# A change to a kernel

A Trainium2 kernel in Tile. Each change is traced through the code before it is run; then its result is given, and at the end why.

## The inputs

From the reference program:

~~~python
D_MODEL = 1024
BATCH = 1
SEQ = 2048
DEPTH = 1
HEAD_DIM = 64
N_Q_HEADS = 8
N_KV_HEADS = 2
Q_PER_KV = N_Q_HEADS // N_KV_HEADS
ATTN_WIDTH = N_Q_HEADS * HEAD_DIM
KV_WIDTH = N_KV_HEADS * HEAD_DIM
WINDOW = 128
ATTN_BLOCK = 128
ROPE_THETA = 10000.0
SSM_HEADS = 8
SSM_HEAD_DIM = 64
SSM_WIDTH = SSM_HEADS * SSM_HEAD_DIM
SSM_GROUPS = 2
HEADS_PER_GROUP = SSM_HEADS // SSM_GROUPS
D_STATE = 128
CONV_WIDTH = 4
CHUNK = 128
CONV_CH = SSM_WIDTH + 2 * SSM_GROUPS * D_STATE
MIX_WIDTH = ATTN_WIDTH + SSM_WIDTH
IN_PROJ = ATTN_WIDTH + 2 * KV_WIDTH + SSM_WIDTH + CONV_CH + SSM_HEADS
D_FF = -(-8 * D_MODEL // (3 * 256)) * 256
N_MOD = 6
EPS = 1e-6
kernel_name = "hymba_swa_sink_ssd_adaln_layer"
~~~

The reference program's inputs, by name, type and shape:

~~~text
x: float32 [1, 2048, 1024]
c: float32 [1, 1024]
positions: int32 [1, 2048]
w_ada: float32 [1, 1024, 6144]
b_ada: float32 [1, 6144]
norm1_w: float32 [1, 1024]
w_in: float32 [1, 1024, 2312]
conv_w: float32 [1, 4, 1024]
conv_b: float32 [1, 1024]
dt_bias: float32 [1, 8]
a_log: float32 [1, 8]
d_skip: float32 [1, 8]
attn_sinks: float32 [1, 8]
ssm_norm_w: float32 [1, 512]
w_out: float32 [1, 1024, 1024]
norm2_w: float32 [1, 1024]
w_gate_up: float32 [1, 1024, 5632]
w_down: float32 [1, 2816, 1024]
final_norm_w: float32 [1024]
~~~

## The kernel

This version passes the check below. Parts that the changes do not touch are left out, as marked.

~~~python
import math
from contextlib import ExitStack, nullcontext
from itertools import chain
import numpy as np
import concourse.bass as bass
import concourse.tile as tile
from concourse import mybir
from concourse.masks import make_identity
from concourse._compat import with_exitstack
F32 = mybir.dt.float32
F32R = mybir.dt.float32r
I32 = mybir.dt.int32
AF = mybir.ActivationFunctionType
ALU = mybir.AluOpType
P = 128
S = 2048
D = 1024
KT = D // P
T = 512
NB = S // T
NT = T // P
FF = 2816
NF = FF // P
KP = NF // 2
# ... lines 25 to 38 left out
def hymba_layer(ctx, tc, xT, xtok, pos, wada, wadk, vecs, rows, wq, wkv, wz, wx, wo, wgu, wd, outT):
    nc = tc.nc
    cst = ctx.enter_context(tc.tile_pool(name="cst", bufs=1))
    wt = ctx.enter_context(tc.tile_pool(name="wt", bufs=1))
    fw = ctx.enter_context(tc.tile_pool(name="fw", bufs=1))
    mixing, projecting, widening = ExitStack(), ExitStack(), ExitStack()
    sb = mixing.enter_context(tc.tile_pool(name="mix", bufs=1, side="right"))
    xp = widening.enter_context(tc.tile_pool(name="mxp", bufs=1))
    ip = projecting.enter_context(tc.tile_pool(name="inp", bufs=1, side="right"))
    pp = ctx.enter_context(tc.tile_pool(name="pp", bufs=1, space=bass.MemoryType.PSUM))
    dr = ctx.enter_context(tc.tile_pool(name="dr", bufs=1, space=bass.MemoryType.DRAM))
    def big(tag, bufs, dt=F32, pool=sb):
        return pool.tile([P, T], dt, name=tag, tag=tag, bufs=bufs)
    def pair(tag, bufs, dt=F32R, pool=sb):
# ... lines 53 to 55 left out
        return pp.tile([P, T], F32, name=tag, tag=tag, bufs=bufs)
    def dense():
        return bank("d", 4)
    def side_bank(i):
        return bank(("am", "at", "sm", "st")[i], 1)
    def tmp():
        return big("t", TMP, pool=fw)
    def sums(pool=fw):
        return big("acc", 1, pool=pool)
    class tiles:
# ... lines 66 to 71 left out
        def m4(self):
            return self.pool.tile([P, 2, T], F32R, name="m4", tag="m4", bufs=self.n4)
    common, extra = tiles(sb, M1, M2, M4), tiles(xp, 3, 9, 4)
    def norm_bank():
        return dense()
    def small(shape, name, bufs=2, dt=F32, pool=sb):
        return pool.tile(shape, dt, name=name, tag=name, bufs=bufs)
    def const(shape, name, dt=F32, pool=sb):
        return pool.tile(shape, dt, name=name, tag=name, bufs=1)
    vec = const([P, 124], "vec", pool=cst)
    nc.sync.dma_start(vec, vecs)
    posi = const([P, S // P], "posi", I32, pool=ip)
    nc.sync.dma_start(posi, pos)
    row = const([P, 32], "row")
# ... lines 86 to 89 left out
    ident = const([P, P], "ident", pool=cst)
    make_identity(nc, ident)
    ones = const([P, P], "ones", pool=cst)
    nc.gpsimd.memset(ones, 1.0)
    invf = const([P, HALF], "invf", pool=ip)
# ... lines 95 to 97 left out
    upper = const([P, P], "upper")
    nc.gpsimd.affine_select(out=upper, in_=ones, pattern=[[1, P]], compare_op=ALU.is_ge, fill=0.0,
                            base=0, channel_multiplier=-1)
    later_f = big("s", 3, pool=fw)[:, 0:P]
    nc.gpsimd.affine_select(out=later_f, in_=ones, pattern=[[-1, P]], compare_op=ALU.is_ge, fill=0.0,
                            base=-1, channel_multiplier=1)
    later_r = const([P, P], "later_r", F32R)
    nc.vector.tensor_copy(later_r, later_f)
    later = later_r.bitcast(F32)
    amask = const([P, 3 * P], "amask")
    nc.gpsimd.memset(amask, 0.0)
    for before in (amask[:, 0:P], amask[:, 2 * P:3 * P]):
        nc.gpsimd.affine_select(out=before, in_=before, pattern=[[1, P]], compare_op=ALU.is_ge, fill=NEG, base=-1,
# ... lines 111 to 113 left out
    halo = const([P, 8, 3], "halo", pool=ip)
    nc.gpsimd.memset(halo, 0.0)
    csil = const([P, D], "csil", pool=ip)
    def silu_rows():
        for i in range(2):
            dg, bk = tmp(), side_bank(i)
            for j in range(4):
                nc.vector.tensor_scalar(dg[:, j * P:(j + 1) * P], ident, ccol[:, 4 * i + j:4 * i + j + 1], 0.0,
                                        ALU.mult, ALU.add)
            nc.tensor.matmul(bk, ones, dg, start=True, stop=True)
            nc.scalar.copy(csil[:, i * T:(i + 1) * T], bk)
    def silu_columns():
        th = tmp()[:, 0:KT]
        nc.scalar.activation(th, ccol, AF.Tanh, scale=0.5)
        nc.vector.scalar_tensor_tensor(ccol, th, 1.0, ccol, ALU.add, ALU.mult)
    mod = const([P, 48], "mod", pool=cst)
# ... lines 130 to 133 left out
    def ada_loads(batch, ws):
        for w, src in zip(ws, wadk[batch]):
            nc.sync.dma_start(w.rearrange("p h t -> p (h t)"), src)
# ... lines 137 to 140 left out
    def ada_columns(out, turned, d):
        line = tmp()[0:1, :]
        nc.scalar.copy(line, out[0:1, :])
        for j in range(4):
            nc.tensor.matmul(turned[:, 2 * j:2 * j + 2], line[:, j * P:(j + 1) * P], ones[0:1, 0:2], start=True, stop=True)
        got = turned[:, 0:8].rearrange("p (j k) -> p j k", k=2)[:, :, 0]
# ... lines 147 to 155 stand in the diff
        with behind(mybir.EngineType.SP):
            for w, hs in zip(ws, halves):
                nc.sync.dma_start(w, wada[i, :, hs])
        for _ in range(2):
            yield
        m, pt = mod[:, i:i + 1], small([P, 1], "part", 1, pool=ip)
        with behind(mybir.EngineType.DVE):
            for w, hs, src, dst in zip(ws, halves, (b_ada[:, i:i + 1], pt), (pt, m)):
                nc.vector.tensor_tensor_reduce(w, w, csil[:, hs], 0.5, src, ALU.mult, ALU.add, dst)
        yield
    dsh = const([P, 4], "dsh", pool=cst)
    scl1 = const([P, 8], "scl1", pool=ip)
    scl2 = const([P, 8], "scl2", pool=cst)
    sh1, gate1, sh2, gate2 = (mod[:, i * 8:(i + 1) * 8] for i in (0, 2, 3, 5))
    cos = const([P, S // P, HALF], "cos", pool=ip)
    sin = const([P, S // P, HALF], "sin", pool=ip)
    posf = const([P, S // P], "posf", pool=ip)
    def rope_angles(lo, hi):
# ... lines 174 to 181 left out
        for dst, turn in ((sin, 0.0), (cos, 0.25)):
# ... lines 183 to 185 left out
            nc.vector.tensor_scalar(k, k, ROUND, turn, ALU.subtract, ALU.subtract)
# ... lines 187 to 190 left out
            angles.append((dst[:, lo:hi, :].rearrange("p t j -> p (t j)"), r))
# ... lines 192 to 195 left out
    def rsqrt(y, ms, n, eng=nc.vector, tag="rsq", pool=cst):
# ... lines 197 to 200 left out
        if eng is nc.gpsimd:
            eng.tensor_scalar(xh, ms, -0.5, 0.0, ALU.mult, ALU.add)
            for _ in range(3):
                eng.tensor_tensor(a, y, y, ALU.mult)
                eng.tensor_tensor(b, a, xh, ALU.mult)
                eng.tensor_scalar(a, b, 1.0, 1.5, ALU.mult, ALU.add)
                eng.tensor_tensor(y, a, y, ALU.mult)
            return
        for _ in range(3):
# ... lines 210 to 213 left out
    def weight(src, n, key, store, fresh=False):
        two = wt.tile([P, 2, 528], F32R, name="w", tag="w", bufs=SPLIT)
        hi, lo = two[:, 0, :n], two[:, 1, :n]
# ... lines 217 to 220 left out
        nc.sync.dma_start(raw[:, :n], src)
        nc.scalar.activation(hi, raw[:, :n], AF.Copy)
        nc.vector.tensor_tensor(lo, raw[:, :n], hi.bitcast(F32), ALU.subtract)
        if store:
            split_d[key] = dr.tile([P, 2, n], F32, name="w_" + "_".join(str(k) for k in key))
            nc.sync.dma_start(split_d[key], two[:, :, :n].bitcast(F32))
        return hi, lo
    def mm3(out, ahi, alo, bhi, blo, first, last):
        nc.tensor.matmul(out, ahi, bhi, start=first, stop=False)
        nc.tensor.matmul(out, ahi, blo, start=False, stop=False)
        mm3.last = nc.tensor.matmul(out, alo, bhi, start=False, stop=last)
    def square_into(acc, x, first, eng=nc.gpsimd, tmp=tmp):
        if first:
            nc.scalar.activation(acc, x, AF.Square)
        else:
            sq = tmp()[:, 0:x.shape[1]]
            nc.scalar.activation(sq, x, AF.Square)
            eng.tensor_tensor(acc, acc, sq, ALU.add)
    def rstd(acc, eng=nc.vector, st=None):
        st, n = norm_bank() if st is None else st, acc.shape[1] // P
        for t in range(n):
            nc.tensor.matmul(st[:, 2 * t:2 * t + 2], acc[:, t * P:(t + 1) * P], ones[:, 0:2], start=True, stop=True)
        return root_of(st, n, eng)
    def root_of(st, n, eng=nc.vector):
        ms = small([P, NT], "ms", 1, pool=cst)[:, 0:n]
        return root_of_sum(ms, n, eng, st[:, 0:2 * n].rearrange("p (t k) -> p t k", k=2)[:, :, 0])
    def root_of_sum(ms, n, eng=nc.vector, total=None):
        nc.vector.tensor_scalar(ms, ms if total is None else total, 1.0 / D, EPS, ALU.mult, ALU.add)
        y = small([P, NT], "rstd", 5, pool=cst)[:, 0:n]
        rsqrt(y, ms, n, eng)
        return y
    def quick_root(st, n, pool):
# ... lines 253 to 255 left out
                                ALU.mult, ALU.add)
        nc.scalar.activation(root, ms, AF.Sqrt)
        nc.vector.reciprocal(y, root)
        nc.vector.tensor_tensor(a, y, y, ALU.mult)
# ... lines 260 to 271 stand in the diff
        hi, lo = into
        nc.scalar.activation(hi, x, AF.Identity, bias=shift)
        nc.vector.scalar_tensor_tensor(lo, x, shift, hi.bitcast(F32), ALU.add, ALU.subtract)
        return hi, lo
    def load_x(b, d):
        x = tmp()
        load_x.last = nc.sync.dma_start(x, xT[b, d])
# ... lines 279 to 286 left out
    def norm1(b, h):
        ss = small([P, 2, NT], "ssq", 1, pool=ip)
        for t in range(NT):
            for i in range(2):
                x = tmp()
                nc.sync.dma_start(x, xtok[b * NT + t, i])
                nc.scalar.activation(x, x, AF.Square, accum_out=ss[:, i, t:t + 1])
        yield
# ... lines 295 to 303 stand in the diff
            for d, x in zip(ds, xs):
                h.append(modulated(x, bc, scl1[:, d:d + 1], sh1[:, d:d + 1], operand()))
            yield
    q_d = [dr.tile([P, T], F32, name=f"q{t}") for t in range(S // P)]
    z_d = [dr.tile([P, T], F32, name=f"z{t}") for t in range(S // P)]
    kv_d = [dr.tile([P, 2 * P], F32, name=f"kv{t}") for t in range(S // P)]
    xs_d = [dr.tile([8, P, T], F32, name=f"xs{b}") for b in range(NB)]
# ... lines 311 to 313 left out
    def rope(dst, src, heads, gt, eng=nc.gpsimd):
        s4 = src.rearrange("p (h two j) -> p h two j", two=2, j=HALF)
# ... lines 316 to 323 left out
        for i, op in ((0, ALU.subtract), (1, ALU.add)):
            eng.tensor_tensor(d4[:, :, i, :], d4[:, :, i, :], t4[:, :, i, :], op)
    def tokens(b, h, name, srcs, n, toks, bank_of=lambda i: dense()):
        per = 2 if n == 256 else 1
        banks = [bank_of(i) for i in range(len(toks) // per)]
        plan = [(i, t, banks[i // per][:, i % per * n:i % per * n + n]) for i, t in enumerate(toks)]
        for kp in range(KT // 2):
            whi, wlo = weight(srcs[kp], 2 * n, (name, kp), b == (0 if name[0] == "z" else 1) and toks[-1] == NT - 1)
            for e in range(2):
                k, cs = 2 * kp + e, slice(e * n, (e + 1) * n)
                for i, t, out in plan:
                    ts = slice(t * P, (t + 1) * P)
                    mm3(out, h[k][0][:, ts], h[k][1][:, ts], whi[:, cs], wlo[:, cs],
# ... lines 337 to 339 left out
        return [(t, out) for _, t, out in plan]
# ... lines 341 to 346 left out
    def two_parts(b, h, name, src, done):
        store, banks = b == (0 if name == "z" else 1), [None, None]
        for kh in range(2):
            for part in range(2):
# ... lines 351 to 353 left out
                for kp in (2 * kh, 2 * kh + 1):
                    whi, wlo = weight(src[part][kp], 512, (f"{name}{part}", kp), store)
                    for e in range(2):
                        k, cs = 2 * kp + e, slice(e * 256, (e + 1) * 256)
                        for t, out in enumerate(outs):
                            ts = slice(t * P, (t + 1) * P)
                            mm3(out, h[k][0][:, ts], h[k][1][:, ts], whi[:, cs], wlo[:, cs],
# ... lines 361 to 363 left out
                if kh:
                    for t, out in enumerate(outs):
                        done(part, t, out)
                yield
    def first_columns(h):
        dt_of[0] = small([P, NT, 8], "dt", 3)
        qb, kb = [dense(), dense(), side_bank(2), side_bank(3)], [dense(), dense()]
        for k in range(KT):
            ws, e, ends = first_ws[k // 2], k % 2, (k == 0, k == KT - 1)
            cs, kvs = slice(e * 256, e * 256 + 256), slice(e * 264, e * 264 + 264)
            for t in range(NT):
                ts = slice(t * P, (t + 1) * P)
                for c in range(2):
                    mm3(qb[t][:, c * 256:c * 256 + 256], h[k][0][:, ts], h[k][1][:, ts], ws[c][0][:, cs], ws[c][1][:, cs],
                        ends[0] and c == 0, ends[1] and c == 1)
            for t in range(2):
                ts = slice(t * P, (t + 1) * P)
                mm3(kb[t][:, 0:264], h[k][0][:, ts], h[k][1][:, ts], ws[2][0][:, kvs], ws[2][1][:, kvs], *ends)
            yield
        for t, ps in enumerate(kb):
            key_value(0, t, ps, nc.vector)
        for t, ps in enumerate(qb):
# ... lines 386 to 388 left out
    def key_value(b, t, ps, eng=nc.gpsimd):
        kv = staged()
        rope(kv[:, 0:P], ps[:, 0:P], 2, b * NT + t, eng)
        nc.scalar.copy(kv[:, P:2 * P], ps[:, P:2 * P])
        nc.vector.tensor_tensor(dt_of[b][:, t, :], ps[:, 2 * P:2 * P + 8], dt_bias, ALU.add)
        nc.sync.dma_start(kv_d[b * NT + t], kv)
    def keys_values(b, h, halves=(0, 1), bank_of=lambda i: dense()):
        if b and 0 in halves:
            dt_of[b] = small([P, NT, 8], "dt", 3)
        for half in halves:
            for t, ps in (yield from tokens(b, h, "kv", wkv, 264, (2 * half, 2 * half + 1), bank_of)):
# ... lines 400 to 409 stand in the diff
                    k = 4 * half + i
                    ws = slice(i * P, (i + 1) * P)
                    mm3(ps, whi[:, ws], wlo[:, ws], h[k][0], h[k][1], k == 0, k == KT - 1)
            cin = small([P, T + 3], "cin", 2, pool=ip)
            nc.gpsimd.tensor_copy(cin[:, 0:3], halo[:, c, :])
            nc.scalar.copy(cin[:, 3:T + 3], ps)
            nc.gpsimd.tensor_copy(halo[:, c, :], cin[:, T:T + 3])
            cv, th, o = big("s", 3, pool=fw), big("s", 3, pool=fw), big("sx", 2, pool=ip)
            nc.scalar.activation(cv, cin[:, 0:T], AF.Identity, scale=conv_w[:, c, 0:1], bias=conv_b[:, c:c + 1])
            nc.scalar.activation(th, cin[:, 1:1 + T], AF.Copy, scale=conv_w[:, c, 1:2])
# ... lines 420 to 428 stand in the diff
            z, th = staged(), big("s", 3, pool=fw)[:, 0:256]
            nc.scalar.activation(th, ps, AF.Tanh, scale=0.5)
            nc.vector.scalar_tensor_tensor(z, th, 1.0, ps, ALU.add, ALU.mult)
            nc.sync.dma_start(z_d[b * NT + t][:, part * 256:part * 256 + 256], z)
        yield from two_parts(b, h, "z", wz, gate)
    spill = [dr.tile([8, P, T], F32, name=f"mix{b}") for b in range(NB)]
    mid = [dr.tile([8, P, T], F32, name=f"mid{b}") for b in range(NB)]
# ... lines 436 to 442 stand in the diff
        u, r, s2, po, av = (scr[:, i * NT * 8:(i + 1) * NT * 8] for i in range(5))
        dt, a = small([P, NT, 8], "dtv", 1), av.rearrange("p (t h) -> p t h", h=8)
        dtf, af = dt.rearrange("p t h -> p (t h)"), a.rearrange("p t h -> p (t h)")
        nc.vector.scalar_tensor_tensor(u, x32, -1.0, x32, ALU.mult, ALU.max)
        nc.scalar.activation(u, u, AF.Exp, scale=-1.0)
# ... lines 448 to 451 left out
        nc.vector.tensor_scalar(po, s2, 1.0 / 17, None, ALU.mult)
        for n in (15, 13, 11, 9, 7, 5, 3):
            nc.vector.scalar_tensor_tensor(po, po, 1.0 / n, s2, ALU.add, ALU.mult)
        nc.vector.scalar_tensor_tensor(po, po, 1.0, u, ALU.add, ALU.mult)
        nc.vector.tensor_scalar(u, x32, 0.0, None, ALU.max)
        nc.vector.scalar_tensor_tensor(dtf, po, 2.0, u, ALU.mult, ALU.add)
# ... lines 458 to 461 left out
        nc.vector.tensor_tensor(alo, a, ahi.bitcast(F32), ALU.subtract)
        yield
        ps = bank("st", 1)
        nc.tensor.matmul(ps[:, 0:32], upper, af, start=True, stop=True)
        nc.tensor.matmul(ps[:, 32:64], later, af, start=True, stop=True)
        nc.tensor.matmul(ps[:, 64:96], ones, af, start=True, stop=True)
# ... lines 468 to 472 left out
    def by_head(x):
        return x.rearrange("p (h d) -> p h d", d=64)
    def attentions(b, m):
        late = []
# ... lines 477 to 484 stand in the diff
                if half == 0:
                    got["out"] = m.m2()
                values(got["out"], pT, slots, half)
                if half:
# ... lines 489 to 492 left out
        def load(t):
            q, kv = m.m2(), m.m1()
            nc.sync.dma_start(kv, kv_d[b * NT + t])
            nc.sync.dma_start(q, q_d[b * NT + t])
            return q, kv
        held, nxt = None, load(0)
        yield
        for t in range(NT):
            gt, (q, kv) = b * NT + t, nxt
            slot = gt % 2
            slots = [0] if gt == 0 else [0, 1]
            mask = amask[:, P:2 * P] if gt == 0 else amask[:, (1 - slot) * P:(3 - slot) * P]
            ps = bank("am", 1)
            nc.tensor.transpose(ps[:, 0:P], kv[:, 0:P], ident)
            nc.scalar.copy(k_ring[:, 0, slot, :], ps[:, 0:P])
            nc.vector.tensor_tensor(k_ring[:, 1, slot, :], ps[:, 0:P], k_ring[:, 0, slot, :].bitcast(F32), ALU.subtract)
            ps = bank("at", 1)
            for j in range(4):
                nc.tensor.transpose(ps[:, j * P:(j + 1) * P], q[:, j * P:(j + 1) * P], ident)
            qT = m.m4()
            qhi, qlo = qT[:, 0, :], qT[:, 1, :]
            nc.scalar.activation(qhi, ps, AF.Copy, scale=0.125)
            nc.vector.scalar_tensor_tensor(qlo, ps, 0.125, qhi.bitcast(F32), ALU.mult, ALU.subtract)
# ... lines 516 to 518 left out
            for pair_of in range(2):
                sms.extend(scores(m, st, qhi, qlo, slots, mask, pair_of))
                probabilities(st, sms, slots, pair_of)
                if pair_of and t + 1 < NT:
                    nxt = load(t + 1)
                yield
                if held:
                    yield from held(pair_of)
            load_values(kv, slot)
            held = values_of(sms, slots, t)
# ... lines 529 to 537 stand in the diff
        mask = mask.rearrange("p (s k) -> p s k", k=P)
        banks = [bank("am", 1), bank("at", 1)]
        for e in range(2):
            js = slice((2 * pair_of + e) * P, (2 * pair_of + e + 1) * P)
            for n, (q, h) in enumerate(((qhi, 0), (qhi, 1), (qlo, 0))):
                for r in range(2):
                    rs = slice(r * 64, (r + 1) * 64)
                    nc.tensor.matmul(banks[r][:, 2 * e * P:(2 * e + ns) * P], q[rs, js],
                                     k_ring[rs, h, 0:ns, :].rearrange("p s k -> p (s k)"), start=e == 0 and n == 0,
                                     stop=e == 1 and n == 2, skip_group_check=True)
        sms = []
        for e in range(2):
            sm = m.m2().rearrange("p (r s k) -> p r s k", r=2, k=P)
            for r in range(2):
                i = 2 * (2 * pair_of + e) + r
                sc = banks[r][:, 2 * e * P:(2 * e + ns) * P].rearrange("p (s k) -> p s k", k=P)
                nc.vector.tensor_tensor_reduce(sm[:, r, 0:ns, :], sc, mask, 1.0, sinks[:, i:i + 1],
                                               ALU.add, ALU.max, mx[:, i:i + 1])
            sms.append(sm)
        return sms
    def probabilities(st, sms, slots, pair_of):
        heads = range(4 * pair_of, 4 * pair_of + 4)
        mx, nm, den, es = (st[:, i, 4 * pair_of:4 * pair_of + 4] for i in range(4))
        ns = len(slots)
        nc.vector.tensor_scalar(nm, mx, -1.0, None, ALU.mult)
        nc.vector.tensor_tensor(es, sinks[:, 4 * pair_of:4 * pair_of + 4], nm, ALU.add)
        for e, i in enumerate(heads):
            sm = sms[i // 2][:, i % 2, 0:ns, :]
# ... lines 566 to 569 left out
        for e, i in enumerate(heads):
            sm = sms[i // 2][:, i % 2, 0:ns, :]
            nc.scalar.activation(sm, sm, AF.Copy, scale=den[:, e:e + 1])
    def transposed(sm, pT, ns, at):
        ps = bank(("am", "at")[at], 1)
        for s in range(ns):
# ... lines 576 to 592 stand in the diff
            xl = m.m4().bitcast(F32).rearrange("p h t -> p (h t)").rearrange("p (c t) -> p c t", c=8)
            z, ts = m.m2(), slice(t * P, (t + 1) * P)
            nc.sync.dma_start(xl, xs_d[b][:, :, ts].rearrange("c p t -> p c t"))
            nc.sync.dma_start(z, z_d[b * NT + t])
            return [xl[:, c, :] for c in range(8)], z
        nxt = load(0)
# ... lines 599 to 602 left out
        def factors(t, g):
            hs, u = slice(4 * g, 4 * g + 4), m.m4()
# ... lines 605 to 610 left out
        def decays(u, cbt):
            sg = bank("sm", 1)
            nc.tensor.matmul(sg, later_r, u[0], start=True, stop=False)
            nc.tensor.matmul(sg, later_r, u[1], start=False, stop=True)
            dm = m.m2()
            nc.scalar.activation(dm, sg, AF.Exp)
# ... lines 617 to 622 stand in the diff
                nc.tensor.transpose(ps[:, c * P:(c + 1) * P], y[:, c * P:(c + 1) * P], ident)
            o3 = o.rearrange("p (c t) -> p c t", c=4)
            for c in range(4):
                nc.scalar.activation(o3[:, c, :], ps[:, c * P:(c + 1) * P], AF.Copy, scale=snw[:, c:c + 1])
            nc.sync.dma_start(dst[4:8, :, ts].rearrange("c p t -> p c t"), o3)
        for t in range(NT):
            ts = slice(t * P, (t + 1) * P)
            x, z = nxt
# ... lines 631 to 633 left out
            for c in range(4):
                nc.tensor.transpose(ps[:, c * P:(c + 1) * P], x[c], ident)
# ... lines 636 to 645 left out
            yield
            ps = bank("st", 1)
            for g in range(2):
                nc.tensor.transpose(ps[:, g * P:(g + 1) * P], x[4 + g], ident)
            btok = m.m1()
# ... lines 651 to 659 stand in the diff
                nxt = load(t + 1)
            old = carry["state"]
            if old is not None:
                y = m.m2()
                yo = bank("st", 1)
# ... lines 665 to 677 left out
            if old is not None:
# ... lines 679 to 691 left out
            o = m.m2()
            for g in range(2):
                nc.scalar.activation(o[:, g * 256:(g + 1) * 256], y[:, g * 256:(g + 1) * 256], AF.Square,
                                     accum_out=ss[:, g:g + 1])
# ... lines 696 to 708 stand in the diff
            hi, lo = into(c)
            m = lo.bitcast(F32)
            nc.sync.dma_start(m, spill[b][c])
            nc.scalar.activation(hi, m, AF.Copy)
            nc.vector.tensor_tensor(lo, m, hi.bitcast(F32), ALU.subtract)
            mix.append((hi, lo))
    def out_proj(b, y_of, mix, bank_of, acc, norm=None, each=lambda c: None):
        for c in range(KT):
# ... lines 717 to 730 stand in the diff
            each(c)
            yield
        def root():
            y_of[b] = rstd(acc, st=norm and norm())
        if norm is None:
            pending.append([4 if b else 9, root])
        else:
            for _ in range(2):
# ... lines 739 to 741 left out
    act_d = [{n: dr.tile([KP, P, T], F32, name=f"act{s}_{n}") for n in ("b11", "b21", "b22", "t1", "t2", "t3", "t4")}
             for s in range(2)]
    held = {}
    def halves(x, eng):
        two = wt.tile([P, 2, 528], F32R, name="w", tag="w", bufs=SPLIT)
        hi, lo = two[:, 0, 0:T], two[:, 1, 0:T]
        nc.scalar.activation(hi, x, AF.Copy)
        eng.tensor_tensor(lo, x, hi.bitcast(F32), ALU.subtract)
        return hi, lo
    def load_w(src):
        raw = wt.tile([P, 528], F32, name="raw", tag="raw", bufs=RAW)[:, 0:T]
        nc.sync.dma_start(raw, src)
        return raw
    def operand_tiles(ops, pool, names):
        for n in names:
            ops[n] = [pair("b", 4 * len(names), pool=pool) for _ in range(4)]
    def fetched_mid(s, k, which):
        h = {}
        for i, j in which:
            x = h[i, j] = tmp()
            scaled.last = nc.sync.dma_start(x, mid[2 * s + j][k + 4 * i])
        return h
    def scaled(s, k, bc, which, h=None):
        h = h or fetched_mid(s, k, which)
        for i, j in which:
            d, x = k + 4 * i, h[i, j]
            nc.vector.scalar_tensor_tensor(x, x, scl2[:, d:d + 1], bc[j], ALU.mult, ALU.mult)
        return h
    def shifted(into, x, sh):
        hi, lo = into
        nc.scalar.activation(hi, x, AF.Identity, bias=sh)
        nc.vector.scalar_tensor_tensor(lo, x, sh, hi.bitcast(F32), ALU.add, ALU.subtract)
    def kept(into, x, eng=nc.gpsimd):
        hi, lo = into
        nc.scalar.activation(hi, x, AF.Copy)
        eng.tensor_tensor(lo, x, hi.bitcast(F32), ALU.subtract)
    def shift_of(k, i):
        return sh2[:, k + 4 * i:k + 4 * i + 1]
    def operands_first(s, ops, bc):
        which = ((0, 0), (1, 0))
        x = fetched_mid(s, 0, which)
        yield
        for k in range(4):
            nxt = fetched_mid(s, k + 1, which) if k < 3 else None
# ... lines 786 to 808 stand in the diff
            nc.vector.scalar_tensor_tensor(t4, h[1, 0], shift_of(k, 1), t2, ALU.add, ALU.subtract)
            for to, x in zip(raw_d[k], (h[1, 1], t3, t2, t4)):
                nc.sync.dma_start(to, x)
            yield
    def operands_kept(ops):
        for k in range(4):
            got = []
            for n, src in zip(("t2", "t3", "b22", "t4"), (2, 1, 0, 3)):
                x = tmp()
                scaled.last = nc.sync.dma_start(x, raw_d[k][src])
                got.append((n, x))
            for n, x in got:
                if n == "b22":
                    shifted(ops[n][k], x, shift_of(k, 1))
                else:
                    kept(ops[n][k], x, nc.vector if n == "t2" else nc.gpsimd)
    def operands_last(s, ops, bc):
        for k in range(4):
# ... lines 827 to 833 stand in the diff
            nc.vector.scalar_tensor_tensor(t3, h[1, 1], dsh[:, k:k + 1], h[0, 1], ALU.add, ALU.subtract)
            kept(ops["t3"][k], t3, nc.vector)
            nc.vector.tensor_tensor(t1, h[0, 1], h[0, 0], ALU.subtract)
            kept(ops["t1"][k], t1)
            yield
            nc.vector.scalar_tensor_tensor(t2, h[0, 0], shift_of(k, 0), t3, ALU.add, ALU.add)
            kept(ops["t2"][k], t2, nc.vector)
            nc.vector.scalar_tensor_tensor(t4, h[1, 0], shift_of(k, 1), t2, ALU.add, ALU.subtract)
            kept(ops["t4"][k], t4)
            yield
    def product(out, a, b, first, ks=range(4)):
        for k in ks:
            ks = slice(k * P, (k + 1) * P)
# ... lines 847 to 850 left out
            mm3.last = nc.tensor.matmul(out, alo, bhi, start=False, stop=k == 3, skip_group_check=True)
    def quad(s, f, ops, banks, fresh, behind):
        with tc.issue_after(scaled.last.ins) if behind else nullcontext():
# ... lines 854 to 856 left out
        s1, s2, s3, s4 = (big("s", 3, pool=fw) for _ in range(4))
        nc.vector.tensor_tensor(s1, a21, a22, ALU.add)
        nc.vector.tensor_tensor(s2, s1, a11, ALU.subtract)
# ... lines 860 to 862 left out
        other.tensor_tensor(s3, a11, a21, ALU.subtract)
        ws3 = halves(s3, nc.vector)
        other.tensor_tensor(s4, a12, s2, ALU.subtract)
# ... lines 866 to 868 left out
        u2, u3, c22 = tmp(), tmp(), tmp()
        product(pa, w11, ops["b11"], True)
        nc.scalar.activation(u2, pa, AF.Copy)
        yield
        product(pa, w12, ops["b21"], False)
        g1, g2 = tmp(), tmp()
        nc.scalar.activation(g1, pa, AF.Tanh, scale=0.5)
        nc.vector.scalar_tensor_tensor(g1, g1, 1.0, pa, ALU.add, ALU.mult)
        yield
        product(pc, ws1, ops["t1"], True)
        nc.scalar.activation(c22, pc, AF.Copy)
        yield
        turns = ((pb, ws2, "t2", True), (pd, ws3, "t3", True), (pc, ws4, "b22", False), (pa, w22, "t4", True))
        if fresh:
            for k in range(4):
                for out, w, name, new in turns:
                    product(out, w, ops[name], new, (k,))
                if k < 3:
                    yield
        def turn(i):
            if not fresh:
                out, w, name, new = turns[i]
                product(out, w, ops[name], new)
# ... lines 892 to 902 left out
        nc.scalar.activation(g2, u2, AF.Tanh, scale=0.5)
# ... lines 904 to 956 left out
        for c, (lo, hi) in ((c + e, chunk) for c in (0, 2) for chunk in CHUNKS for e in range(2)):
# ... lines 958 to 974 left out
    class pairs:
# ... lines 976 to 982 left out
        def stage(self, name, act):
            s = self.s
            names = ("b11", "b21", "t4", "t2", "t3", "t1", "b22")
            src = ((0, 0), (0, 1), (1, 1), "s2", "s3", "s1", "s4")[names.index(name)]
# ... lines 987 to 1048 left out
        def last(self, act, of, gate):
# ... lines 1050 to 1069 left out
            def done(part, c, ps):
                ts = halves_of[part]
# ... lines 1072 to 1105 left out
            drain(ends[0])
            drain(ends[1])
    def final(b, x2, ts, acc, last=False):
# ... lines 1109 to 1111 left out
        bc = spread(y, bc=side_bank(2 if last else 3))
# ... lines 1113 to 1125 left out
    def drain(side):
        for _ in side:
            pass
    def opening():
# ... lines 1130 to 1138 left out
        st = side_bank(2)
# ... lines 1140 to 1165 left out
        def pair_ready(kp, raws):
# ... lines 1167 to 1182 left out
            last = nc.vector.tensor_tensor(ws[2][1], raws[2], ws[2][0].bitcast(F32), ALU.subtract)
# ... lines 1184 to 1189 left out
        for _ in range(4):
            taken[0] += 1
            spare.append(ip.tile([P, 2, T], F32R, name="hl0", tag="hl0", bufs=4).bitcast(F32))
        first = ada_loads(0, spare)
        rows4, rows5 = rows_of(4, extra.m4), rows_of(5, extra.m4)
        line = side_bank(0)
        reduced(8, rows0[0])
        bc = spread(root_of(st, NT), bc=side_bank(1))
# ... lines 1198 to 1203 left out
        raws.append(fetched(1))
        rows6, rows7 = rows_of(6, common.m4), rows_of(7, common.m4)
        next(main)
        vectors(4, rows4)
        vectors(5, rows5)
        ada_columns(line, side_bank(0), 2)
        next(main)
        pair_ready(1, raws[1])
        raws.append(fetched(2))
        next(main)
        next(main)
        pair_ready(2, raws[2])
        raws.append(fetched(3))
        next(main)
        next(main)
# ... lines 1219 to 1221 left out
        next(main)
        next(main)
        return h, main, fetched.last
    first_ws, pair_done = [], [None]
    with tc.manual_schedule(engines={mybir.EngineType.PE, mybir.EngineType.DVE, mybir.EngineType.SP,
                                     mybir.EngineType.Activation}):
# ... lines 1228 to 1232 left out
    def rest_of_ada():
        for i in (*range(16, 24), *range(32, 40), *range(24, 32), *range(40, 48)):
# ... lines 1235 to 1237 left out
            if i == 31:
                nc.vector.tensor_tensor(dsh, sh2[:, 4:8], sh2[:, 0:4], ALU.subtract)
        nc.vector.tensor_scalar(gate2, gate2, 0.5, None, ALU.mult)
    y_of, sides, due, pending, ada_rest = {}, [], [0.0], [], []
    def tick(ratio):
# ... lines 1243 to 1247 left out
        if ada_rest:
            next(ada_rest[0], None)
        due[0] += ratio
        while due[0] >= 1.0:
            due[0] -= 1.0
            while sides and next(sides[0], sides) is sides:
                sides.pop(0)
    def beside(main, ratio):
        for i, _ in enumerate(main):
            yield i
            tick(ratio)
    def run(main, ratio):
        drain(beside(main, ratio))
    def finish(last):
        while last in sides:
            if next(sides[0], sides) is sides:
                sides.pop(0)
    def both(*gens):
        live = list(gens)
        while live:
            for g in list(live):
                if next(g, g) is g:
                    live.remove(g)
                else:
# ... lines 1272 to 1279 stand in the diff
        next(g)
        pending.extend([[n, lambda: next(g)] for n in at])
        return h
    def take(g, n):
        for _ in range(n):
            next(g)
    with tc.manual_schedule(engines={mybir.EngineType.PE}):
        with tc.issue_after(first_done.ins):
            drain(main)
            rest = rest_of_ada()
            run(keys_values(0, h, (1,), side_bank), 0)
            with tc.issue_after(last_fetched.ins):
                nxt = norm_ahead(1, (10, 13, 15, 19, 22))
            pending.append([14, lambda: rope_tables(rope_angles(NT, S // P))])
        prepared(0)
        att = attentions(0, common)
        pending.append([10, lambda: next(att)])
        run(convolved(0, h), 0)
        sides.append(att)
# ... lines 1299 to 1301 left out
        h = nxt
        nxt = norm_ahead(2, (14, 18, 20, 30, 33))
# ... lines 1304 to 1309 left out
        sides.append(mix1)
        h = nxt
        ada_rest.append(rest)
# ... lines 1313 to 1315 left out
        nxt = norm_ahead(3, (8, 13, 22, 34, 37))
        run(convolved(2, h), MIX)
        finish(mix0)
        mix = []
        g = gated(2, h)
        take(g, 4)
        for _ in range(4):
# ... lines 1323 to 1325 left out
        run(out_proj(0, y_of, mix, lambda c: dense(), sums()), MIX1)
        h = nxt
        run(queries(3, h), MIX1)
        run(keys_values(3, h), MIX1)
        mix = []
        finish(mix1)
# ... lines 1332 to 1338 stand in the diff
        run(out_proj(1, y_of, mix, lambda c: dense(), sums()), 0.5)
        widening.close()
        early = ctx.enter_context(ExitStack())
        bp = early.enter_context(tc.tile_pool(name="b0", bufs=1, reuse_waits="tile"))
        bcs, ops = [spread(y_of[0], bc=side_bank(2))], {}
# ... lines 1344 to 1357 stand in the diff
    sides.extend([attentions(3, common), ssds(2, stepping[2], common), ssds(3, stepping[3], common)])
    projecting.close()
    def quads(s, ops, banks, behind, before_last=None):
        for f in range(NF):
            if before_last and f == NF - 1:
                before_last()
            yield from quad(s, f, ops, banks(f), f == 0, f == behind)
    bp = early.enter_context(tc.tile_pool(name="b0l", bufs=1, reuse_waits="tile"))
    operand_tiles(ops, bp, ("b22", "t3", "t2", "t4"))
    main = quads(0, ops, lambda f: [dense() for _ in range(4)], 1)
    next(main)
    operands_kept(ops)
    for _ in beside(main, RATIO_UP):
# ... lines 1371 to 1376 left out
    mixes, ops = {2: [], 3: []}, {}
    def output(b, bank_of, each=lambda c: None):
        yield from out_proj(b, y_of, mixes[b], bank_of, sums(op), lambda: side_bank(2), each)
    def loaded(b, c):
        mixed(b, mixes[b], (c,), lambda c: pair("mo", 11, pool=op))
    def first_output():
# ... lines 1383 to 1386 left out
        yield from output(2, lambda c: side_bank(c % 2), lambda c: loaded(3, c - 5) if c > 4 else None)
# ... lines 1388 to 1392 left out
    def first_operands():
        bc = big("bc", 1, pool=op)
        nc.scalar.copy(bc, spread(y_of[2], bc=side_bank(3)))
        yield from operands_first(1, ops, [bc])
    def last_operands():
        bcs = [spread(y_of[2 + j], bc=side_bank(j)) for j in range(2)]
        yield from operands_last(1, ops, bcs)
    first = first_output()
    sides.append(first)
    drain(beside(main, 0.5))
    early.close()
    dn = ctx.enter_context(tc.tile_pool(name="dn", bufs=1, reuse_waits="tile"))
    down0, down1 = pairs(0), pairs(1)
    def ring(s, name, pool, n):
        act = []
        return act, (act.append(x) for x in tokens_of(s, name, pool, n))
    with tc.tile_pool(name="b1", bufs=1, reuse_waits="tile") as bp, ExitStack() as late:
        operand_tiles(ops, bp, ("b11", "b21"))
        act, coming = ring(0, "b11", dn, KP)
        second = second_output()
        for i, _ in enumerate(first):
            if i % 2:
                next(coming, None)
        next(second)
        sides[:] = [first_operands()]
        for _ in beside(second, 0.3):
            next(coming, None)
        drain(coming)
# ... lines 1421 to 1423 left out
        operand_tiles(ops, bp, ("t1", "b22", "t3", "t2", "t4"))
        sides.append(last_operands())
        for name, after in (("b11", "b21"), ("b21", "t4"), ("t4", None)):
            nxt, coming = ring(0, after, dn, KP) if after else (None, None)
            for i in beside(down0.stage(name, act), 0.3):
                if after and i in (8, 9):
                    for _ in range(4):
                        next(coming, None)
            if after:
                drain(coming)
# ... lines 1434 to 1437 left out
        for i, _ in enumerate(quads(1, ops, lambda f: [side_bank(i) if f % 2 else dense() for i in range(4)], 0)):
# ... lines 1439 to 1442 left out
        drain(sums_of)
        drain(coming)
# ... lines 1445 to 1449 left out
    for at, (d, name) in enumerate(todo):
        nxt, coming = ring(todo[at + 1][0].s, todo[at + 1][1], *rings[(at + 1) % 2]) if at + 1 < len(todo) else (None, ())
# ... lines 1452 to 1459 left out
        drain(coming)
# ... lines 1461 to 1511 left out
~~~

## The check

Each version is built for the chip and then run in the instruction-level simulator with its race detector on. The run must end, and the outputs must be finite and agree with the reference within bounds. A version can fail by a data race, a semaphore race, a deadlock, NaN or inf, wrong values, a read of memory that it has not written, or a refusal by the build. The simulator fills memory that was never written with NaN and refuses most reads of bytes that still belong to an earlier tile. Tile gives a tile its slot at its first write; tiles of one tag take their slots in the order in which the code first writes them, while other ready work may be reordered; a deadlock over slots is found when the kernel is built.

## Change 1, to the kernel above

~~~diff
--- before.py
+++ after.py
@@ -147,9 +147,10 @@
         for at, src in ((8 + d, got[:, 0:2]), (d, got[:, 2:4])):
             nc.vector.scalar_tensor_tensor(mod[:, at:at + 2], src, 0.5, b_ada[:, at:at + 2], ALU.mult, ALU.add)
         nc.vector.scalar_tensor_tensor(scl1[:, d:d + 2], mod[:, 8 + d:10 + d], 1.0, n1w[:, d:d + 2], ALU.add, ALU.mult)
+    held_back = set()
     def behind(engine):
         traced = nc.cur_bb.bb.instructions
-        return tc.issue_after(next(i for i in reversed(traced) if i.engine == engine))
+        return tc.issue_after(next(i for i in reversed(traced) if i.engine == engine and i.name not in held_back))
     def ada_later(i):
         halves = [slice(0, T), slice(T, D)]
         ws = [big("aw", 2, pool=ip) for _ in halves]
@@ -260,12 +261,16 @@
         nc.vector.scalar_tensor_tensor(a, a, -0.5, ms, ALU.mult, ALU.mult)
         nc.vector.scalar_tensor_tensor(y, a, 1.5, y, ALU.add, ALU.mult)
         return y
-    def spread(y, eng=nc.vector, bc=None):
-        dg, n = tmp(), y.shape[1]
+    def diagonal(y):
+        n = y.shape[1]
+        dg = tmp()[:, 0:n * P]
         for t in range(n):
-            spread.last = eng.tensor_scalar(dg[:, t * P:(t + 1) * P], ident, y[:, t:t + 1], 0.0, ALU.mult, ALU.add)
-        bc = (norm_bank() if bc is None else bc)[:, 0:n * P]
-        nc.tensor.matmul(bc, ones, dg[:, 0:n * P], start=True, stop=True)
+            nc.vector.tensor_scalar(dg[:, t * P:(t + 1) * P], ident, y[:, t:t + 1], 0.0, ALU.mult, ALU.add)
+        return dg
+    def spread(y, bc=None, dg=None):
+        dg = diagonal(y) if dg is None else dg
+        bc = (norm_bank() if bc is None else bc)[:, 0:dg.shape[1]]
+        nc.tensor.matmul(bc, ones, dg, start=True, stop=True)
         return bc
     def modulated(x, bc, scale, shift, into):
         nc.vector.scalar_tensor_tensor(x, x, scale, bc, ALU.mult, ALU.mult)
@@ -295,9 +300,10 @@
         ms = small([P, NT], "ms", 1, pool=cst)
         nc.vector.tensor_tensor(ms, ss[:, 0, :], ss[:, 1, :], ALU.add)
         y = root_of_sum(ms, NT)
+        dg = diagonal(y)
         yield
         bc = big("bc", 1, pool=xp)
-        nc.scalar.copy(bc, spread(y))
+        nc.scalar.copy(bc, spread(y, dg=dg))
         for ds in (range(KT // 2), range(KT // 2, KT)):
             xs = [load_x(b, d) for d in ds]
             yield
@@ -400,10 +406,17 @@
                 key_value(b, t, ps)
             yield
     def convolved(b, h):
+        ending = []
+        def end(c, cv, th, o):
+            nc.scalar.activation(th, cv, AF.Tanh)
+            nc.vector.scalar_tensor_tensor(o, th, 1.0, cv, ALU.add, ALU.mult)
+            nc.sync.dma_start(xs_d[b][c], o)
         for c in range(8):
             ps = dense()
             for half in range(2):
                 if half:
+                    if ending:
+                        end(*ending.pop())
                     yield
                 whi, wlo = weight(wx[c, half], T, ("x", c, half), b == 0)
                 for i in range(4):
@@ -420,9 +433,9 @@
             nc.vector.scalar_tensor_tensor(cv, ps, conv_w[:, c, 3:4], cv, ALU.mult, ALU.add)
             nc.vector.scalar_tensor_tensor(th, cin[:, 2:2 + T], conv_w[:, c, 2:3], th, ALU.mult, ALU.add)
             nc.gpsimd.tensor_tensor(cv, cv, th, ALU.add)
-            nc.scalar.activation(th, cv, AF.Tanh)
-            nc.vector.scalar_tensor_tensor(o, th, 1.0, cv, ALU.add, ALU.mult)
-            nc.sync.dma_start(xs_d[b][c], o)
+            ending.append((c, cv, th, o))
+            if c == 7:
+                end(*ending.pop())
             yield
     def gated(b, h):
         def gate(part, t, ps):
@@ -436,7 +449,7 @@
     carry = {"state": None}
     neg_a = const([P, 8], "neg_a")
     k_ring = const([P, 2, 2, P], "k_ring", F32R)
-    v_ring = const([P, 2, 2, P], "v_ring", F32R)
+    v_ring = const([P, 2, P], "v_ring")
     def steps(b):
         x32 = dt_of[b].rearrange("p t h -> p (t h)")
         scr = tmp()
@@ -477,8 +490,7 @@
         def values_of(sms, slots, t):
             got = {}
             def turn(half):
-                pT = [m.m4().rearrange("p h t -> p (h t)").rearrange("p (b j k) -> p b j k", b=4, j=2)
-                      for _ in range(2)]
+                pT = m.m4().bitcast(F32).rearrange("p h t -> p (h t)").rearrange("p (b j k) -> p b j k", b=4, j=2)
                 for j in range(2):
                     transposed(sms[2 * half + j], pT, len(slots), j)
                 yield
@@ -529,9 +541,7 @@
         for half in range(2):
             yield from held(half)
     def load_values(kv, slot):
-        v, vhi, vlo = kv[:, P:2 * P], v_ring[:, slot, 0, :], v_ring[:, slot, 1, :]
-        nc.scalar.copy(vhi, v)
-        nc.gpsimd.tensor_tensor(vlo, v, vhi.bitcast(F32), ALU.subtract)
+        nc.gpsimd.tensor_copy(v_ring[:, slot, :], kv[:, P:2 * P])
     def scores(m, st, qhi, qlo, slots, mask, pair_of):
         mx = st[:, 0, :]
         ns = len(slots)
@@ -576,17 +586,14 @@
             for r in range(2):
                 nc.tensor.transpose(ps[:, (2 * s + r) * P:(2 * s + r + 1) * P], sm[:, r, s, :], ident)
         ps = ps[:, :2 * P * ns].rearrange("p (b k) -> p b k", k=P)
-        hi, lo = (pT[i][:, 0:2 * ns, at, :] for i in range(2))
-        nc.scalar.activation(hi, ps, AF.Copy)
-        nc.vector.tensor_tensor(lo, ps, hi.bitcast(F32), ALU.subtract)
+        nc.scalar.copy(pT[:, 0:2 * ns, at, :], ps)
     def values(out, pT, slots, half):
         po = bank("am", 1)[:, 0:2 * P]
-        order = [(s, i, j) for s in range(len(slots)) for i, j in ((0, 0), (0, 1), (1, 0))]
-        for n, (s, i, j) in enumerate(order):
+        for s, slot in enumerate(slots):
             for r in range(2):
                 rs = slice(r * 64, (r + 1) * 64)
-                nc.tensor.matmul(po[rs, :], v_ring[:, slots[s], i, rs].bitcast(F32), pT[j][:, 2 * s + r].rearrange("p j q -> p (j q)").bitcast(F32),
-                                 start=n == 0, stop=n == len(order) - 1)
+                nc.tensor.matmul(po[rs, :], v_ring[:, slot, rs], pT[:, 2 * s + r].rearrange("p j q -> p (j q)"),
+                                 start=s == 0, stop=s == len(slots) - 1)
         nc.scalar.copy(out[:, half * 2 * P:(half + 1) * 2 * P], po)
     def ssds(b, stepping, m):
         def load(t):
@@ -617,6 +624,10 @@
             d3 = dm.rearrange("p (h l) -> p h l", h=4)
             nc.vector.tensor_tensor(d3, d3, cbt.unsqueeze(1).broadcast_to([P, 4, P]), ALU.mult)
             return dm
+        def normed(y, rs):
+            for g in range(2):
+                gs = slice(g * 256, (g + 1) * 256)
+                nc.scalar.activation(y[:, gs], y[:, gs], AF.Copy, scale=rs[:, g:g + 1])
         def turned(y, o, ts):
             ps = bank("st", 1)
             for c in range(4):
@@ -651,9 +662,11 @@
             nc.scalar.copy(btok, ps[:, 0:2 * P])
             ms = [decays(u, cbt[:, 0, :])]
             u = factors(t, 1)
-            yield
             if out:
-                turned(*out)
+                normed(out[0], out[3])
+            yield
+            if out:
+                turned(*out[:3])
                 yield
             ms.append(decays(u, cbt[:, 1, :]))
             if t + 1 < NT:
@@ -696,13 +709,12 @@
             nc.vector.tensor_scalar(ss, ss, 1.0 / 256, EPS, ALU.mult, ALU.add)
             rs = small([P, 2], "rs", 2)
             rsqrt(rs, ss, 2, nc.gpsimd, "rss", sb)
-            for g in range(2):
-                gs = slice(g * 256, (g + 1) * 256)
-                nc.scalar.activation(y[:, gs], y[:, gs], AF.Copy, scale=rs[:, g:g + 1])
-            out = (y, o, ts)
-            yield
-        yield
-        turned(*out)
+            out = (y, o, ts, rs)
+            yield
+        yield
+        normed(out[0], out[3])
+        yield
+        turned(*out[:3])
         yield
     def mixed(b, mix, cs, into):
         for c in cs:
@@ -717,14 +729,14 @@
             ps = bank_of(c)
             for half in range(2):
                 if half:
+                    x = tmp()
+                    nc.sync.dma_start(x, xT[b, c])
                     yield
                 whi, wlo = weight(wo[c, half], T, ("o", c, half), b == 0, b > 1)
                 for i in range(4):
                     k = 4 * half + i
                     ws = slice(i * P, (i + 1) * P)
                     mm3(ps, whi[:, ws], wlo[:, ws], mix[k][0], mix[k][1], k == 0, k == KT - 1)
-            x = tmp()
-            nc.sync.dma_start(x, xT[b, c])
             nc.vector.scalar_tensor_tensor(x, ps, gate1[:, c:c + 1], x, ALU.mult, ALU.add)
             nc.sync.dma_start(mid[b][c], x)
             square_into(acc, x, c == 0, nc.vector if b < 2 else nc.gpsimd)
@@ -786,23 +798,39 @@
             with behind(mybir.EngineType.DVE):
                 h = scaled(s, k, bc, which, x)
             x = nxt
-            if s:
-                for i in range(2):
-                    nc.sync.dma_start(scaled_d[i][k], h[i, 0])
+            for i in range(2):
+                nc.sync.dma_start(scaled_d[s][i][k], h[i, 0])
             shifted(ops["b11"][k], h[0, 0], shift_of(k, 0))
             shifted(ops["b21"][k], h[1, 0], shift_of(k, 1))
             yield
-    scaled_d = [[dr.tile([P, T], F32, name=f"scaled{i}{k}") for k in range(4)] for i in range(2)]
+    scaled_d = [[[dr.tile([P, T], F32, name=f"scaled{s}{i}{k}") for k in range(4)] for i in range(2)] for s in range(2)]
+    scaled_01 = [dr.tile([P, T], F32, name=f"scaled01{k}") for k in range(4)]
+    def fetched_scaled(src, x=None):
+        x = tmp() if x is None else x
+        nc.sync.dma_start(x, src)
+        return x
     def operands_between(s, ops, bc):
+        def load(k):
+            return fetched_mid(s, k, ((0, 1),)), fetched_scaled(scaled_d[s][0][k])
+        nxt = load(0)
+        yield
         for k in range(4):
-            h = scaled(s, k, bc, ((0, 0), (0, 1)))
-            nc.vector.tensor_tensor(h[0, 1], h[0, 1], h[0, 0], ALU.subtract)
-            kept(ops["t1"][k], h[0, 1])
+            (x, x00), nxt = nxt, load(k + 1) if k < 3 else None
+            with behind(mybir.EngineType.DVE):
+                h = scaled(s, k, bc, ((0, 1),), x)
+            nc.sync.dma_start(scaled_01[k], h[0, 1])
+            nc.vector.tensor_tensor(x00, h[0, 1], x00, ALU.subtract)
+            kept(ops["t1"][k], x00)
             yield
     raw_d = [[dr.tile([P, T], F32, name=f"raw_{n}{k}") for n in ("b22", "t3", "t2", "t4")] for k in range(4)]
     def sums_ahead(s, bc):
         for k in range(4):
-            h = scaled(s, k, bc, ((1, 1), (0, 1), (0, 0), (1, 0)))
+            h = fetched_mid(s, k, ((1, 1),))
+            for at, src in (((0, 1), scaled_01[k]), ((0, 0), scaled_d[s][0][k]), ((1, 0), scaled_d[s][1][k])):
+                h[at] = fetched_scaled(src)
+            yield
+            with behind(mybir.EngineType.DVE):
+                scaled(s, k, bc, ((1, 1),), h)
             t3, t2, t4 = h[0, 1], h[0, 0], h[1, 0]
             nc.vector.scalar_tensor_tensor(t3, h[1, 1], dsh[:, k:k + 1], h[0, 1], ALU.add, ALU.subtract)
             nc.vector.scalar_tensor_tensor(t2, h[0, 0], shift_of(k, 0), t3, ALU.add, ALU.add)
@@ -827,7 +855,7 @@
             h = {}
             for i in range(2):
                 h[i, 0] = tmp()
-                nc.sync.dma_start(h[i, 0], scaled_d[i][k])
+                nc.sync.dma_start(h[i, 0], scaled_d[s][i][k])
             h.update(scaled(s, k, bc, ((1, 1), (0, 1))))
             shifted(ops["b22"][k], h[1, 1], shift_of(k, 1))
             t3, t1, t2, t4 = h[1, 1], h[0, 1], h[0, 0], h[1, 0]
@@ -1272,8 +1300,10 @@
                     yield
     stepping = {}
     def prepared(b):
+        before = len(nc.cur_bb.bb.instructions)
         stepping[b] = steps(b)
         next(stepping[b])
+        held_back.update(i.name for i in nc.cur_bb.bb.instructions[before:])
     def norm_ahead(b, at):
         h = []
         g = norm1(b, h)
@@ -1332,7 +1362,7 @@
         sides.append(attentions(2, common))
         conv = convolved(3, h)
         mixed(1, mix, range(KT), lambda c: operand() if c % 2 else halved(extra.m4()))
-        for _ in range(4):
+        for _ in range(6):
             take(conv, 1)
             tick(0.5)
         prepared(3)
@@ -1344,14 +1374,16 @@
         operand_tiles(ops, bp, ("b11", "b21", "t1"))
         firsts = operands_first(0, ops, bcs)
         for i in beside(chain(conv, gated(3, h)), 0.5):
+            if i == 5:
+                drain(firsts)
+                dg = diagonal(y_of[1])
             if i == 6:
-                drain(firsts)
-                bcs.append(spread(y_of[1], bc=side_bank(3)))
+                bcs.append(spread(y_of[1], bc=side_bank(3), dg=dg))
                 firsts = operands_between(0, ops, bcs)
-            if i == 12:
+            if i == 11:
                 drain(firsts)
                 firsts = sums_ahead(0, bcs)
-            if i < 5 or 6 <= i < 14 and i % 2 == 0 or 12 <= i < 20 and i % 2:
+            if i != 5:
                 next(firsts, None)
         drain(firsts)
         drain(rest)
~~~

### Trace

1. Hunks in diff order.
 - `held_back` and `behind`: anchor choice for `tc.issue_after`.
 - `diagonal`/`spread`: the "t" tile is split from the ones matmul; `eng` and `spread.last` go.
 - `norm1`: `dg` lives across one yield.
 - `convolved`: tanh, gate and store deferred by half a column (tags "s", "sx", `xs_d`).
 - `v_ring` becomes [P,2,P] F32; `values_of`, `load_values`, `transposed` and `values` lose the hi/lo split (tag "m4", banks am/at).
 - `ssds`: scaling moves to `normed`, with one more yield.
 - `out_proj`: `x` loaded before the half yield.
 - `scaled_d` indexed by s; new `scaled_01`; `operands_between`, `sums_ahead` and `operands_last` read from them.
 - `prepared` records names; six conv trips are taken ahead instead of four; the trip numbers change.

2. `behind` and `held_back`. The set is defined before any generator runs, and `prepared` adds the names of `instructions[before:]`. The filter picks an earlier DVE instruction, so the added edge still points backwards in code order. The new uses enclose only `scaled(..., x)` or `scaled(..., h)` with a non-empty dict, so `h or fetched_mid` issues no DMA there. No forward edge arises.

3. `spread`. Printed calls pass `bc=` by keyword, or `dg=`. Four trips of `diagonal` fill columns 0:128 up to 384:512, and the matmul reads `dg`, 512 columns, into one 2 KiB bank, which is the per-matmul limit the Trainium skill gives in "PSUM — Partial Sum Buffer". Whether an unprinted line reads `spread.last` cannot be seen.

4. Does `dg`, held across a yield, starve tag "t"? Its reader is on PE, which keeps code order. In `norm1` one slot is held, and the four `xs` tiles come only after `spread` is traced. At i=5 one slot is held until i=6, where two loads follow. TMP is not printed, but the kernel already holds four `xs` across a yield and traces `operands_first` with two `x` and two `nxt` live. One held tile is below these.

5. `convolved`, by hand. At c=0, half 1, `ending` is empty; after the taps it holds (0, cv, th, o). At c=1, half 1, `end` pops it before the yield, and only later are the new cv and th made. At c=7 the list is popped at half 1 for c=6, and again by `if c == 7`. All eight `xs_d[b][c]` stores are traced before the last yield. A tick now meets cv and th live, two of three "s" slots. Could a side's "s" tile block? The finishing operations are ACT and DVE work depending on the `cv` add, with no later PE instruction, and only PE is held in order in that block. They can run and free the slots. `o` is first written inside `end`, once per column, so two "sx" slots suffice.

6. Attention values. `m.m4()` is [P,2,512]; as F32 it is 1024 = 4·2·128. `transposed` writes `pT[:, 0:2 * ns, at, :]`, shape [P,2ns,128], from `ps` of the same shape. `values` reads `pT[:, 2 * s + r]`, 256 columns, and `v_ring[:, slot, rs]`, 64 columns, giving 64 partitions by 256 in `po[rs, :]`. Blocks 2s+r below 2·ns are all written, for j=0 and j=1.

7. Flags there. With `slots=[0]` one matmul per r has start and stop; with two, s=0 starts and s=1 adds. r=0 covers partitions 0–63 and r=1 covers 64–127. The Trainium skill's PSUM page makes the cleared zone bank by quadrant, so the second start does not clear the first half's bits.

8. Precision and rewriting of `v_ring`. The old matmuls already took F32 views of hi and lo; the single F32 product of unsplit values loses no term. `gpsimd.tensor_copy` reads SBUF `kv`, so the rule that this engine cannot touch PSUM is kept. `held(pair_of)` for t−1 is traced before `load_values(kv, slot)`, so Tile orders the overwrite after the old reads.

9. `ssds`. `out=(y,o,ts,rs)`; at the next t, `normed(out[0], out[3])` scales y, then after a yield `turned(*out[:3])`. At the end `normed` precedes `turned`. `rs` has two slots and the next is made after `normed`. The extra yield lengthens the generator, but `finish(mix0)` and `finish(mix1)` run to exhaustion, and `sides` is a queue, so `first_output` stands behind `ssds(3)`. Lines 1371 to 1376 are not shown.

10. `out_proj`. `x` occupies one "t" slot across a tick. Its last reads come after half 1's matmuls, whose other needs are traced earlier or freed earlier; `sq` still comes later. Every trip c writes `x` by DMA before `scalar_tensor_tensor` reads it.

11. Is each scaled value the one meant? `operands_first` stores h[i,0], scaled by bc[0] and before shift, in `scaled_d[s][i][k]`; `shifted` does not alter x. `operands_between` scales (0,1) with bc[1], stores it to `scaled_01[k]`, then forms h01 − x00, the former sign. `sums_ahead` loads (0,1), (0,0) and (1,0) already scaled and scales only (1,1). The old four factors are preserved. `operands_last(1, ...)` reads `scaled_d[1]`, written by `operands_first(1, ...)`. Printed callers of `operands_between` and `sums_ahead` use s=0 only, matching the single `scaled_01`.

12. Trip count. Conv has 16 yields; six are taken, ten remain, and `gated` adds eight: i=0..17. `operands_first` has 1+4 yields, i=0..4; at i=5 it is drained. `operands_between` has 1+4, i=6..10; at i=11 it is drained. `sums_ahead` has eight: seven at i=11..17, the last by `drain(firsts)`. Each store is thus traced before its load.

13. Is `y_of[1]` present at i=5, one trip earlier than before? `pending.append([4, root])` comes when `out_proj(1)` ends, before its last tick. The body at i=5 follows five ticks, i=0..4. A count of 4 fires on the fourth tick, or on the fifth if tested below zero. The counting lines are left out, but either reading is met.

14. Banks sm and st hold the two spreads from before i=0 and from i=6. `attentions(2)` uses am and at; `ssds` and the later `steps` part, which take sm and st, join `sides` only after `drain(firsts)`. No cycle follows.

15. Weighing: no fault is established. The riskiest new accesses are `y_of[1]` at i=5, closed by the count `4 if b else 9`, and `scaled_01`, closed by `drain(firsts)` at i=11. Residual risk lies in unseen TMP and side-draining lines. The forecast is a pass.

Verdict before the run: it passes the check (chance of passing: 86 in 100).

### Result

The version passed the check. It also gave the right result on a Trainium2 chip.

## Why change 1 passed

A near version deadlocked:

~~~text
DeadlockException: Deadlock detected!
Tile dtv_7281 (needed by I-7298, InstTensorScalarPtr from kernel.py::469) is waiting for a slot of tag 'dtv' (without tag= or offset=, a tile's tag is its name) of pool 'mix' (bufs=1); all of that tag's slots are held by dtv_4305.
Tile aw_7380 (needed by I-7382, InstDMACopy from kernel.py::158) is waiting for a slot of tag 'aw' (without tag= or offset=, a tile's tag is its name) of pool 'inp' (bufs=2); all of that tag's slots are held by aw_7217, aw_7218.
[cut]
~~~

From that version to this one:

~~~diff
--- before.py
+++ after.py
@@ -148,7 +148,8 @@
             nc.vector.scalar_tensor_tensor(mod[:, at:at + 2], src, 0.5, b_ada[:, at:at + 2], ALU.mult, ALU.add)
         nc.vector.scalar_tensor_tensor(scl1[:, d:d + 2], mod[:, 8 + d:10 + d], 1.0, n1w[:, d:d + 2], ALU.add, ALU.mult)
+    held_back = set()
     def behind(engine):
         traced = nc.cur_bb.bb.instructions
-        return tc.issue_after(next(i for i in reversed(traced) if i.engine == engine))
+        return tc.issue_after(next(i for i in reversed(traced) if i.engine == engine and i.name not in held_back))
     def ada_later(i):
         halves = [slice(0, T), slice(T, D)]
@@ -1300,6 +1301,8 @@
     stepping = {}
     def prepared(b):
+        before = len(nc.cur_bb.bb.instructions)
         stepping[b] = steps(b)
         next(stepping[b])
+        held_back.update(i.name for i in nc.cur_bb.bb.instructions[before:])
     def norm_ahead(b, at):
         h = []
~~~

The change could most easily have broken at the anchor that `behind` picks for `ada_later`. Without the filter it could choose a DVE instruction just traced by `prepared`. That part of `steps` fills `dtv`, a tag with `bufs=1`, so it must wait until the earlier block's tile is released.

The near version shows this. I-7298 waits for dtv_7281 while dtv_4305 holds the only slot, and the load I-7382 waits for aw_7380 while aw_7217 and aw_7218 hold both slots. Those two are freed by the `tensor_tensor_reduce` calls inside `behind(mybir.EngineType.DVE)`.

The message is cut. The likely rest is `prepared(3)`: the reduces feed `mod`, and `sums_ahead` needs `dsh`, which is made from its `sh2` columns. `ssds(2, ...)`, which releases the older `dtv`, needs bank st, and the spread of `y_of[1]` in that bank is read until the last `scaled` of `sums_ahead`.

Here `held_back.update(...)` records the names from `prepared`, and `i.name not in held_back` skips them. Ready reduces can then pass the waiting instructions. The deciding rule comes from the code and message: an edge to an earlier instruction still deadlocks if that instruction waits for a slot whose release depends on the later one.

The unfiltered line stood in the passing kernel. Likely another DVE anchor protected it: this change takes six conv trips before `prepared(3)`, not four.

The trace in hindsight. The forecast was right. The trip and shape counts are these: ten conv trips remaining plus eight of `gated` give 18, `operands_between` runs at 6..10, `sums_ahead` takes seven at 11..17, and 4·2·128 is 1024.

Step 2 came nearest to the deciding place but closed it with "No forward edge arises". That is true but not sufficient, since the near version's anchor also pointed backwards. The slot of `dtv` behind the anchor was never examined, so the pass was reached without the main risk closed.

Steps 4 and 9 rested on left-out lines (TMP, side draining), and step 13 on a guess about how `pending` counts. The result settles those doubts for this version.

To carry over. When instructions are anchored behind "the latest traced" one on an engine, and pacing changes or a new caller appears, check whether that anchor can be waiting for a pool slot whose release depends on the anchored work. A backward edge alone does not rule out a deadlock.
